# A change to a kernel

A Trainium2 kernel in raw Bass. Each change is traced through the code before it is run; then its result is given, and at the end why.

## The inputs

From the reference program:

~~~python
D_MODEL = 1024
BATCH = 1
SEQ = 256
DEPTH = 1
DEC_BATCH = 1
DEC_SEQ = 1024
PAST_LEN = 128
D_RNN = D_MODEL // 2
N_RNN_HEADS = 8
RNN_HEAD_DIM = D_RNN // N_RNN_HEADS
CONV_RNN_WIDTH = 4
LRU_C = 8.0
D_CONV = D_MODEL // 2
CONV_WIDTH = 31
D_IN = 2 * D_RNN + 2 * D_CONV
N_MEM = 256
N_XHEADS = 4
XHEAD_DIM = D_MODEL // N_XHEADS
N_PEER_HEADS = 8
N_KEYS = 128
N_EXPERTS = N_KEYS * N_KEYS
PEER_TOPK = 16
D_QUERY = 256
D_SUBKEY = D_QUERY // 2
PEER_BLOCK = 128
EPS = 1e-6
kernel_name = "hybrid_rglru_conformer_peer_encoder"
~~~

The reference program's inputs, by name, type and shape:

~~~text
x_prompt: float32 [1, 256, 1024]
x_sample: float32 [1, 1024, 1024]
mem_prompt: float32 [1, 256, 1024]
mem_sample: float32 [1, 256, 1024]
g_mix: float32 [1, 1024]
w_in: float32 [1, 1024, 2048]
conv4_w: float32 [1, 4, 512]
conv4_b: float32 [1, 512]
lru_wa: float32 [1, 2, 8, 64, 64]
lru_ba: float32 [1, 2, 8, 64]
lru_wx: float32 [1, 2, 8, 64, 64]
lru_bx: float32 [1, 2, 8, 64]
lru_lam: float32 [1, 2, 512]
conv31_w: float32 [1, 31, 512]
conv31_b: float32 [1, 512]
conv_ln_g: float32 [1, 512]
conv_ln_b: float32 [1, 512]
g_out_rnn: float32 [1, 512]
g_out_conv: float32 [1, 512]
w_out: float32 [1, 1024, 1024]
g_xattn: float32 [1, 1024]
g_mem: float32 [1, 1024]
w_xq: float32 [1, 1024, 1024]
w_xkv: float32 [1, 1024, 2048]
w_xo: float32 [1, 1024, 1024]
g_peer: float32 [1, 1024]
w_pq: float32 [1, 1024, 2048]
peer_sub_keys: float32 [1, 8, 2, 128, 128]
peer_u: float32 [1, 16384, 1024]
peer_v: float32 [1, 16384, 1024]
g_final: float32 [1024]
~~~

## The kernel

This version passes the check below. Parts that the changes do not touch are left out, as marked.

~~~python
import concourse.bass as bass
from concourse import mybir
from contextlib import ExitStack
P = 128
D = 1024
KD = D // P
SEQ = (256, 1024)
T = sum(SEQ)
NB = T // P
NBG = (SEQ[0] // P, SEQ[1] // P)
NMEM = 256
MB = NMEM // P
# ... lines 13 to 15 left out
PH = 8
NK = 128
TOPK = 16
PICKS = PH * TOPK
# ... lines 20 to 51 left out
ITEM_AT = [("z", i) for i in range(Z_ITEMS)] + B_ITEMS + [(kind, i) for kind in ("w", "pq") for i in range(W_ITEMS)]
FEED = ([("z", i) for i in range(Z_ITEMS)] + [(kind, i) for kind in "kv" for i in range(4)]
        + [("pq", n) for n in range(W_ITEMS)]
        + [("pq", 8), ("pq", 9), ("pq", 10), ("pq", 11), ("w", 0), ("w", 1), ("w", 2), ("pq", 12), ("pq", 13), ("w", 3),
           ("w", 4), ("pq", 14), ("pq", 15), ("w", 5), ("w", 6), ("w", 7)],
# ... lines 57 to 63 stand in the diff
ZW = 64
TURN = 6
TURNS = PICKS / TURN
GROUP = 4
TT = PICKS // GROUP
Q = 4
QP = PICKS // Q
ND = 2
NG = NB - ND
SHARED = ND * P
EI = NK // 2
BATCH = 8
BUILDS = SHARED // BATCH
ROUTED = {w: (2 * w - 2, 2 * w - 1) for w in (3, 4, 5)}
# ... lines 78 to 84 stand in the diff
SECOND = dict(taps=7.5, slice2=(0.8, 1.5, 1.9, 2.6), gain=2.2, norm=4.2, h1=4.6, slice3=(4.8, 5.3, 5.7, 6.3), soft=6.1,
              slice4=(6.7, 7.2, 7.5, 8.1), x2=7.9, norm2=8, tr=8.4, slice5=(8.7, 9.2, 9.6, 10.1),
              slice6=(11.2, 11.7, 12, 13.1), mix=(3.4, 10, 11, 12.9, 14, 15, 16), q=(18, 19, 20, 21))
def paced(n):
    lo = (1.5, 11.3)[n]
    at = lambda turn: lo + 0.57 * (turn - 3)
    return {name: tuple(at(x) for x in turn) if isinstance(turn, tuple) else at(turn) for name, turn in STEADY.items()}
PACED = [paced(0), paced(1)]
def places():
    whole, done, out = sum(LENGTH[kind] for kind, _ in STEPS), 0, []
    for kind, i in STEPS:
        at = done / whole * sum(WINDOW_LENGTH.values())
        for w in sorted(WINDOW_LENGTH):
            if at < WINDOW_LENGTH[w]:
                out.append((w, at / WINDOW_LENGTH[w] * TURNS, kind, i))
                break
            at -= WINDOW_LENGTH[w]
        done += LENGTH[kind]
    return out
# ... lines 104 to 110 stand in the diff
    if n < LENT_FROM:
# ... lines 112 to 118 stand in the diff
V_SLOT = [n % VG for n in range(NG * TT)]
def former(slots, n):
    return max((i for i in range(n) if slots[i] == slots[n]), default=None)
def turns(slots, n):
    return slots[:n + 1].count(slots[n])
# ... lines 124 to 151 left out
class Group:
    def __init__(self, g, sem):
        self.g, self.T, self.nb, self.first = g, SEQ[g], NBG[g], g * NBG[0]
        self.rows = [(self.first + i) * P for i in range(self.nb)] + [T + (2 * g + i) * P for i in range(MB)]
        self.tiles = [(lo, min(BANK, self.T - lo)) for lo in range(0, self.T, BANK)]
# ... lines 157 to 162 left out
        self.out_done, self.out_took = for_group("out_done"), for_group("out_took")
        self.feed, self.slot = FEED[g], FED_SLOT[g]
        self.x_again = [[sem(f"x_again{i}{h}_{g}") for h in range(2)] for i in range(2 * g)]
        self.x1_store = [[sem(f"x1_store{i}{h}_{g}") for h in range(2)] for i in range(2 * g)]
class Again:
    def __init__(self, sem, past):
        self.sem, self.past = sem, past
    def at(self, n):
        return self.past + n
class Attention:
    def __init__(self, xc, ac, bc, turned, scored, logits):
        self.XC, self.AC, self.BC, self.turned, self.scored, self.logits = xc, ac, bc, turned, scored, logits
def build(nc, a):
# ... lines 176 to 183 left out
    h_d = nc.dram_tensor("h_scratch", (NG, P, D), f32).ap()
    ht_d = nc.dram_tensor("ht_scratch", (ND, P, KD, P), f32).ap()
    ctx = ExitStack()
    with ctx:
# ... lines 188 to 196 left out
        CI16 = sb("CI16", PICKS, u32)[:, :]
        IDX = [sb(f"IDX{i}", PICKS, u32)[:, :] for i in range(2)]
        IDXT = [sb(f"IDXT{i}", PICKS, u32)[:, :] for i in range(3)]
        GAT = [sb(f"GAT{i}", PICKS)[:, :] for i in range(2)]
        DOT = [sb(f"DOT{i}", PICKS)[:, :] for i in range(2)]
        ACTS, ACTT = sb("ACTS", PICKS)[:, :], sb("ACTT", P)[:, :]
# ... lines 203 to 206 left out
        ps = ctx.enter_context(nc.psum_tensor("ps", [P, 8 * BANK], f32))
        UR, VR = 0, RU * D
        H_AT = VR + RV * D
        SET_AT = H_AT + 2 * D
        QK_AT = SET_AT + 3 * D
        VO_AT = QK_AT + KD * D
        WP_AT = VO_AT + KD * D
        def cut(at, words):
            assert at + words <= WORDS
            return arena[:, at:at + words]
        def bank(b, n=1):
            return ps[:, b * BANK:(b + n) * BANK]
        u_slot = [cut(UR + r * D, D) for r in range(RU)]
        v_slot = [cut(VR + r * D, D) for r in range(RV)]
        H = [cut(H_AT + i * D, D) for i in range(2)]
        QK, VO = cut(QK_AT, KD * D), cut(VO_AT, KD * D)
        WPA, WPB = cut(WP_AT, KD * D), cut(WP_AT + KD * D, KD * D)
# ... lines 224 to 226 left out
        u_slot += H
        UT = [cut(QK_AT + i * D, D) for i in range(4)]
        VT = [cut(QK_AT + (4 + i) * D, D) for i in range(4)]
        HT = cut(VO_AT, ND * D)
        ht = HT.rearrange("p (k t) -> p k t", k=KD)
# ... lines 232 to 243 stand in the diff
        def tiles_of(b):
            return (first, side, later)[min(b, 2)]
        def score_bank(b, q):
            return bank((4 + q % 2, (0, 2, 3, 0)[q], 6 + q % 2)[min(b, 2)])
# ... lines 248 to 254 stand in the diff
        CAND = AC[:, 2 * TOPK * TOPK:]
        ACC = bank(0, 2)
        m0, m1 = Group(0, sem), Group(1, sem)
        at = [WP_AT]
        def take(words):
            at[0] += words
            return cut(at[0] - words, words)
# ... lines 262 to 270 left out
        m0.WO = u_slot[:RU] + [H[0], cut(VR + 7 * D, D), take(D)]
# ... lines 272 to 276 left out
        m0.RING = [cut(i, 2 * D) for i in (VR, VR + 2 * D, SET_AT + D, VR + 5 * D, GG_AT, GG_AT + 2 * D)]
        m0.xs = [cut(VO_AT + i * D, D) for i in range(4)]
        m0.junk = m0.TS
        m0.SQ = [m0.AF, m0.AB, m0.A2, m0.TQ]
        m0.zbank = lambda n, t: bank(4 + n % 4)
        m0.turn_bank = lambda i: bank((4, 6, 0, 2)[i], 2)
        m0.b_bank = lambda n: bank(2 + n % 2)
        m0.rnn_col = bank(0)[:, 300:302]
        m0.out_bank = lambda b, half: bank(half)
        m0.xtile = lambda b, half: (XC if b == 0 else side.XC)[:, half * BANK:(half + 1) * BANK]
        at[0] = WP_AT
        m1.xp_at, m1.pitch = at[0], SEQ[1] + 3
        m1.XP = [take(SEQ[1] + 3) for _ in range(CH)]
        m1.GG = [take(SEQ[1]) for _ in range(CH)]
        m1.AF, m1.AB, m1.A2 = (take(D) for _ in range(3))
        m1.XR = [take(D) for _ in range(2)]
        XS0, XS1 = take(D), take(D)
        m1.CI = [cut(VO_AT + 4 * D + c * (SEQ[1] + 30), SEQ[1] + 30) for c in range(3)] + [take(SEQ[1] + 30)]
        E2 = take(D)
        m1.gm_at = (VO_AT + 4 * D + 3 * (SEQ[1] + 30), at[0])
        m1.GM = [cut(m1.gm_at[0] + 64 * i, 64) for i in range(14)] + [take(64) for _ in range(2)]
        m1.TH2 = take(256)
        m1.TS = m1.CI[3][:, 0:D]
        m1.HT = QK.rearrange("p (k t) -> p k t", k=KD)
        m1.KV = cut(QK_AT, KD * NMEM)
        m1.MT = [t.rearrange("p (k t) -> p k t", k=4) for t in (E2, XS0)]
        m1.TH, m1.TQ, m1.TX, m1.TB = XC, AC, BC, XS1
        m1.WO = [m1.AF, m1.AB, m1.A2, m1.XR[0], m1.XR[1], H[1], E2, XS1]
        m1.RING = [cut(VO_AT + i * D, 2 * D) for i in (0, 2)]
        m1.xs = [m1.AF, m1.AB, m1.A2]
        m1.junk = m1.XR[0]
        subk = [XS1, m1.TS]
        QPT = [m1.XR[1][:, i * BANK:(i + 1) * BANK] for i in range(2)]
        w_stage = [cut(VO_AT + i * D, D) for i in (4, 5, 6)]
        w_bank = lambda n: bank(4 + n % 2)
        m1.SQ = [m1.AF, m1.AB, m1.A2, m1.TQ]
        m1.zbank = lambda n, t: bank(4 + (2 * n + t) % 4)
        m1.turn_bank = lambda i: bank(6, 2)
        m1.b_bank = lambda n: bank(6 + n % 2)
        m1.rnn_col = bank(5)[:, 320:328]
        m1.out_bank = lambda b, half: bank(6 + half)
        m1.xtile = lambda b, half: (XC if b == 0 else XS0 if b % 2 else H[0])[:, half * BANK:(half + 1) * BANK]
        stage = [BC[:, 0:BANK], BC[:, BANK:], AC[:, BANK:], XS0[:, 0:BANK], XS0[:, BANK:]]
        lent = m1.WO[0:4]
        def index_bank(b):
            return bank((4, 1, 7)[min(b, 2)])[:, 0:P]
        def turned_acts(b):
            return (bank(7) if b >= DENSE_FROM - 1 else bank(6) if b else ACC)[:, 0:P]
        def x2_tile(b):
            return H[0] if b == 0 else XC if b == NG else HT[:, 0:D] if b == NG + 1 else E2
        def sums(b):
            return ACC if b < NG else bank(2 + 2 * (b - NG), 2)
        def nth_final(b):
            return b if b < NG - 1 else NB - 1 if b == NG - 1 else b - 1
        def g_final(b):
            return BC
        groups = (m0, m1)
        def xp4(i):
            g, lo, n = SLICES[i]
            m = groups[g]
            return cut(m.xp_at, CH * m.pitch).rearrange("p (c w) -> p c w", c=CH)[:, :, lo:lo + n]
        def ts4(i):
            g, lo, n = SLICES[i]
            return (AC if i == 1 else groups[g].TS)[:, 0:CH * n].rearrange("p (c w) -> p c w", c=CH)
        def deviations(i):
            return groups[SLICES[i][0]].TH2[:, 0:SLICES[i][2]]
        def stat_bank(i, n):
            return bank((0, 4)[i] + n if i < 2 else 2 + n)
        def conv_col(i):
            return stat_bank(i, 1)[:, 300:300 + SLICES[i][2] // P]
        def conv_rr(i):
            g, lo, n = SLICES[i]
            at = NB + groups[g].first + lo // P
# ... lines 350 to 353 left out
        m1.x_load, m1.w_load, m1.w_past = x_load[0:3], w_load[2:4], [m0.slot.count(2), m0.slot.count(3)]
# ... lines 355 to 399 left out
        x2_store, h2_ready = sem("x2_store"), sem("h2_ready")
        t3_done, h_ready, h_placed, s_done, s_read, ex_in, ex_out = (sem(n) for n in
            ("t3_done", "h_ready", "h_placed", "s_done", "s_read", "ex_in", "ex_out"))
        idx_ready, idx_turned, idxt_ready = (sem(n) for n in ("idx_ready", "idx_turned", "idxt_ready"))
        u_load = [sem(f"u_load{r}") for r in range(RU_ALL)]
        v_load = [sem(f"v_load{r}") for r in range(VG)]
        dot_ready, gelu_ready, a_ready, a_turned, at_ready = (sem(n) for n in
            ("dot_ready", "gelu_ready", "a_ready", "a_turned", "at_ready"))
        z_zero, z_ready, v_used = sem("z_zero"), sem("z_ready"), sem("v_used")
        x2t_load, gf_load, y_added, ss3, y_ready2, y_store = (sem(n) for n in
            ("x2t_load", "gf_load", "y_added", "ss3", "y_ready2", "y_store"))
        hk_ready, hk_store = sem("hk_ready"), sem("hk_store")
        hd_load = [Again(x_load[i], 16 * (1 + len(range(i, m1.nb + MB, 3)))) for i in range(2)]
# ... lines 413 to 417 left out
        dex_in, dex_out, dg_ready, dg_turned, gt_ready = (Again(n, m0.nb + MB) for n in
# ... lines 419 to 422 left out
        vd_done, wm_ready = Again(m0.out_done, 4 * m0.nb), Again(m0.out_took, 4 * m0.nb)
        block = ctx.enter_context(nc.Block())
        @block.sync
        def _(sp):
# ... lines 427 to 432 left out
            def wait_item(m, kind, i):
# ... lines 434 to 436 left out
                elif kind == "w":
                    sp.wait_ge(w_done, 4 * (i + 1))
                elif kind == "pq":
# ... lines 440 to 455 left out
            def gate_tile(m, lo, hi):
                at = m.gm_at[0] if lo == 0 else m.gm_at[1]
                return cut(at, 64 * (hi - lo)).rearrange("p (m n) -> p m n", m=hi - lo)
            def load_wo(m, k):
                sp.dma_start(m.WO[k], a["w_out"][k * P:(k + 1) * P, :]).then_inc(m.wo_load, 16)
            def load_again(m, b):
                for half in range(2):
                    if m.g == 1 and b >= 3:
                        sp.wait_ge(m.x1_store[b % 2][half], 16 * stored(b - 2))
# ... lines 465 to 468 left out
            def store_x1(b):
                for half in range(2):
                    sp.wait_ge(m1.out_took, 4 * b + 3 + half)
                    dst = x1_d[m1.rows[b]:m1.rows[b] + P, half * BANK:(half + 1) * BANK]
                    sp.dma_start(dst, m1.xtile(b, half)).then_inc(m1.x1_store[b % 2][half], 16)
            def flat(x):
                return x.rearrange("p k n -> p (k n)")
            def load_x1(b):
                sp.wait_ge(idxt_ready, b)
                for half in range(2):
                    sp.wait_ge(m1.x1_store[b % 2][half], 16 * stored(b - 2))
                sp.dma_start(XC, x1_d[b * P:(b + 1) * P, :]).then_inc(x1_load, 16)
            def store_x2(b):
                sp.wait_ge(x2_ready, b + 1)
                sp.dma_start(x2_d[b * P:(b + 1) * P, :], tiles_of(b).XC).then_inc(x2_store, 16)
# ... lines 484 to 490 stand in the diff
                    sp.wait_ge(y_store, 16 * b)
# ... lines 492 to 504 stand in the diff
            def load_ut(c):
                if c >= 4:
                    sp.wait_ge(ua_done.sem, ua_done.at(c - 3))
                sp.dma_start(UT[c % 4], a["ut"][c]).then_inc(ut_load[c % 4].sem, 16)
# ... lines 509 to 514 left out
            def store_y(b):
                sp.wait_ge(y_ready2, nth_final(b) + 1)
                sp.dma_start(a["out"][b * P:(b + 1) * P, :], x2_tile(b)).then_inc(y_store, 16)
# ... lines 518 to 546 left out
            sp.wait_ge(m0.out_done, 8)
# ... lines 548 to 573 left out
            for j in range(2, Z_ITEMS + 16):
                load_item(m1, j)
                if j == Z_ITEMS + 5:
                    sp.wait_ge(rnn_summed, 2)
                    sp.wait_ge(h_placed, 1)
# ... lines 579 to 585 left out
            sp.wait_ge(dot_ready, max(n for n in range(2 * PICKS) if U_SLOT[n] == RU + 1) + 1)
# ... lines 587 to 592 left out
            sp.wait_ge(m1.out_done, 4)
            for k in range(4):
                sp.dma_start(lent[k], vo_d[:, 4 + k, :]).then_inc(vo_lent, 16)
            def load_w(j):
# ... lines 597 to 599 left out
                elif j == KD + 3:
# ... lines 601 to 615 left out
            sp.wait_ge(dot_ready, max(n for n in range(2 * PICKS) if U_SLOT[n] == RU) + 1)
            load_x2(0)
# ... lines 618 to 621 left out
            sp.wait_ge(y_store, 16)
# ... lines 623 to 627 left out
            for b in range(2, m1.nb):
                store_x1(b)
                if b + 2 < m1.nb:
                    load_again(m1, b + 2)
            for b in (m1.nb - 2, m1.nb - 1):
                for half in range(2):
                    sp.wait_ge(m1.x1_store[b % 2][half], 16 * stored(b))
            sp.wait_ge(m1.out_done, 4 * m1.nb)
            sp.dma_start(wp[0], wp_d[:, :, 0:D]).then_inc(wp_load, 16)
            sp.dma_start(wp[1], wp_d[:, :, D:2 * D]).then_inc(wp_load, 16)
            load_x2(1)
            for w in ROUTED:
                one, two = ROUTED[w]
                load_x1(one)
# ... lines 642 to 669 stand in the diff
            load_vt(1)
            sp.wait_ge(s_done, Q * NB)
            load_final(4)
            load_h(7)
# ... lines 674 to 677 left out
            for w in WINDOW_LENGTH:
                late = [i for turn, kind, i in steps_in(w) if kind == "chunk" and turn > 5]
                for turn, kind, i in steps_in(w):
                    if kind == "chunk" and i >= 2:
                        load_chunk(i)
                    if kind == "chunk" and i == late[0]:
                        store_y(w - 2)
                        load_x2(w - 1)
            load_x2(NG)
            load_x2(NG + 1)
            store_y(NG)
            store_y(NG + 1)
            store_y(NG - 1)
            sp.wait_ge(y_store, 16 * NB)
        @block.gpsimd
        def _(g):
# ... lines 694 to 706 left out
            def gather_u(b, k):
                n = b * PICKS + k
                if k % QP == 0:
                    g.wait_ge(idx_ready, Q * b + k // QP + 1)
                if n >= RU and former(U_SLOT, n) is not None:
                    g.wait_ge(dot_ready, former(U_SLOT, n) + 1)
                if n == LENT_FROM:
                    g.wait_ge(dot_ready, PICKS)
# ... lines 715 to 720 stand in the diff
                g.indirect_dma_start(out=u_slot[U_SLOT[n]], out_offset=None, in_=a["u"],
                                     in_offset=bass.IndirectOffsetOnAxis(ap=IDX[b][:, k:k + 1], axis=0))\
                 .then_inc(u_load[U_SLOT[n]], 16)
            def gather_v(b, tt):
                group = b * TT + tt
                if tt == 0:
                    g.wait_ge(idxt_ready, b + 1)
# ... lines 728 to 737 left out
            for k in range(PICKS):
# ... lines 739 to 743 left out
            for b in range(2, NG):
# ... lines 745 to 748 left out
            for tt in range(TT):
                gather_v(NG - 1, tt)
        @block.scalar
        def _(act):
            own = [0]
            def link(ins):
                own[0] += 1
                ins.then_inc(act_own, 1)
                act.wait_ge(act_own, own[0])
# ... lines 758 to 762 left out
            def normed(m, i):
                act.wait_ge(m.rstd_ready, i + 1)
                x = m.xs[i % len(m.xs)]
                act.activation(x, x, ACT.Copy, scale=xrs[:, i:i + 1]).then_inc(m.xn_ready, 1)
            def turned(m, i):
                act.wait_ge(m.tr_done, i + 1)
                for k in range(KD):
                    if i < m.nb:
                        dst, g = m.HT[:, k, i * P:(i + 1) * P], col("g_mix", k)
                    else:
                        dst, g = m.MT[k // 4][:, k % 4, (i - m.nb) * P:(i - m.nb + 1) * P], col("g_mem", k)
                    ins = act.activation(dst, m.turn_bank(i)[:, k * P:(k + 1) * P], ACT.Copy, scale=g)
                ins.then_inc(m.ht_ready, 1)
            act.wait_ge(eps_ready, 1)
            for i in range(m0.nb + MB):
# ... lines 778 to 780 left out
            normed(m0, m0.nb + MB - 1)
# ... lines 782 to 785 left out
            def take_job(m, n):
# ... lines 787 to 791 left out
                if job[0] == "gate" and job[1] == "a":
# ... lines 793 to 795 left out
                    elif m.g == 1:
                        act.wait_ge(idx_turned, 2)
                        act.wait_ge(ex_in, 2)
                for t, (lo, size) in enumerate(m.tiles):
                    src = m.zbank(n, t)[:, 0:size]
                    act.wait_ge(m.tile_done, n * len(m.tiles) + t + 1)
                    if job[0] == "z" and job[1] == "x":
                        ins = act.activation(m.XP[job[2]][:, A4 + lo:A4 + lo + size], src, ACT.Copy)
                    elif job[0] == "z" and job[1] == "g":
                        ins = act.activation(m.GG[job[2]][:, lo:lo + size], src, ACT.Gelu_apprx_tanh)
                    elif job[0] == "z":
# ... lines 807 to 828 left out
            def rnn_squares(m, c):
                act.activation(m.SQ[c][:, 0:m.T], m.GG[c], ACT.Square).then_inc(sq_ready, 1)
                act.wait_ge(sq_ready, CH * m.g + c + 1)
                act.activation(m.GG[c], m.GG[c], ACT.Copy, scale=col("g_rnn", c)).then_inc(yg_ready, 1)
            def rnn_roots(m):
                act.wait_ge(rnn_summed, m.g + 1)
                act.activation(rr[:, m.first:m.first + m.nb], m.rnn_col, ACT.Sqrt, bias=eps).then_inc(rnn_rooted, 1)
            def take_a(n):
# ... lines 837 to 842 left out
                act.activation(dst, src, ACT.Copy).then_inc(m0.b_took, 1)
            def take_b(m, n):
# ... lines 845 to 847 left out
                if kind in ("k", "v"):
                    act.activation(m.KV[:, 2 * i * NMEM:(2 * i + 2) * NMEM], src, ACT.Copy).then_inc(m.b_took, 1)
                    return
                scale = 1.0 / 16 if kind == "qk" else 1.0
                if n not in STAGED:
                    act.activation(qk[:, 2 * q:2 * q + 2, i * NMEM:(i + 1) * NMEM], src.rearrange("p (j n) -> p j n", j=2),
                                   ACT.Copy, scale=scale).then_inc(m.b_took, 1)
# ... lines 855 to 859 left out
                act.activation(stage[s], src, ACT.Copy, scale=scale).then_inc(m.b_took, 1)
# ... lines 861 to 866 left out
            def take_w(n):
# ... lines 868 to 874 left out
                act.activation(dst, w_bank(n), ACT.Copy).then_inc(w_took, 1)
# ... lines 876 to 902 left out
            def silu_squares(i):
# ... lines 904 to 906 left out
                for c in range(CH):
                    ins = act.activation(xp4(i)[:, c, :], xp4(i)[:, c, :], ACT.Copy, scale=gain[:, c:c + 1])
# ... lines 909 to 954 left out
            def front_norm(tiles, n):
                act.activation(tiles.AC, tiles.XC, ACT.Square, accum_out=ms)
# ... lines 957 to 959 left out
                act.activation(tiles.AC, tiles.XC, ACT.Copy, scale=rs).then_inc(front_normed, 1)
            def norm1(b):
                if b < 2:
                    act.wait_ge(m0.out_took, 4 * b + 4)
                elif b == 2:
# ... lines 965 to 968 left out
                front_norm(tiles_of(b), 2 * b)
            def softmax(b):
                tiles = tiles_of(b)
                scores = tiles.logits
                act.wait_ge(mx_ready, b + 1)
                for h in range(NH):
                    ins = act.activation(tiles.BC[:, h * NMEM:(h + 1) * NMEM], scores[:, h * NMEM:(h + 1) * NMEM],
                                         ACT.Exp, bias=nmx[:, h:h + 1], accum_out=sme[:, h:h + 1])
                ins.then_inc(p_ready, 1)
            def keep_probs(b):
                tiles = tiles_of(b)
                act.wait_ge(pt_done, b + 1)
                act.activation(tiles.AC, tiles.scored if b < 2 else tiles.turned, ACT.Copy).then_inc(pt_ready, 1)
            def keep_queries(b):
                tiles = tiles_of(b)
                for half in range(2):
                    part = slice(half * BANK, (half + 1) * BANK)
                    act.wait_ge(qa_done, 2 * b + half + 1)
                    act.activation(tiles.AC[:, part], tiles.scored[:, part], ACT.Copy, scale=1.0 / 16).then_inc(qa_ready, 1)
            def keep_values(b):
                tiles = tiles_of(b)
                act.wait_ge(ov_done, b + 1)
                act.activation(tiles.BC, tiles.turned, ACT.Copy).then_inc(ov_ready, 1)
            def take_query(b, q):
# ... lines 993 to 995 left out
                act.activation(QPT[q % 2], query_bank(b), ACT.Copy).then_inc(qp_ready, 1)
            def norm2(b):
                act.wait_ge(x2_ready, b + 1)
                front_norm(tiles_of(b), 2 * b + 1)
            def keep_h(b):
                act.wait_ge(t3_done, b + 1)
                act.activation(H[b], tiles_of(b).scored, ACT.Copy).then_inc(h_ready, 1)
            def place_h():
                act.wait_ge(idx_ready, 2 * Q)
# ... lines 1005 to 1011 stand in the diff
                upto(at["soft"])
                softmax(b)
# ... lines 1014 to 1022 stand in the diff
            def keep_gates(e):
                act.wait_ge(dg_turned.sem, dg_turned.at(e + 1))
                act.activation(GT[e], bank(6 + e)[:, 0:P], ACT.Copy).then_inc(gt_ready.sem, 1)
            def take_built(n):
# ... lines 1027 to 1030 left out
                act.activation(GD[:, :, at:at + BATCH], bank(6 + n % 2).rearrange("p (t i) -> p i t", t=BATCH), ACT.Copy)\
                   .then_inc(g_took.sem, 1)
            def chunk_gelu(c):
# ... lines 1034 to 1036 left out
                act.activation(WD[c % 4], bank(6 + c % 2)[:, 0:SHARED], ACT.Gelu_apprx_tanh)\
                   .then_inc(wg_ready.sem, 1)
            gelus = [0]
            def gelu(b):
# ... lines 1041 to 1045 left out
                act.wait_ge(dot_ready, (b + 1) * PICKS)
                act.activation(ACTS, DOT[b % 2], ACT.Gelu_apprx_tanh).then_inc(gelu_ready, 1)
            def keep_turned(b):
                act.wait_ge(a_turned, b + 1)
                act.activation(ACTT, turned_acts(b), ACT.Copy).then_inc(at_ready, 1)
                act.wait_ge(at_ready, b + 1)
            def spread(n):
# ... lines 1053 to 1059 left out
                turned = ACTT.rearrange("p (g t) -> p g t", g=GROUP)
                act.activation(z[:, :, 31], turned[:, :, tt], ACT.Copy).then_inc(z_ready, 1)
# ... lines 1062 to 1066 left out
            def final(b):
                act.wait_ge(y_added, nth_final(b) + 1)
                act.activation(AC, x2_tile(b), ACT.Square, accum_out=fms)
# ... lines 1070 to 1104 left out
            turned(m1, 0)
            squares(m1, 3)
            norm2(1)
            turned(m1, 1)
            squares(m1, 4)
            normed(m1, 3)
            turned(m1, 2)
# ... lines 1112 to 1115 left out
            turned(m1, 3)
            take_query(1, 1)
            normed(m1, 5)
            turned(m1, 4)
            squares(m1, 6)
            keep_w(0)
            turned(m1, 5)
# ... lines 1123 to 1126 left out
            turned(m1, 6)
# ... lines 1128 to 1130 left out
            turned(m1, 7)
# ... lines 1132 to 1135 left out
            turned(m1, 8)
            take_query(1, 3)
            normed(m1, 9)
            turned(m1, 9)
# ... lines 1140 to 1183 left out
            upto(TURNS)
            for w in ROUTED:
                upto = walker(w)
                upto(1)
# ... lines 1188 to 1193 stand in the diff
                    dense_exp(1)
                    keep_gates(0)
                    keep_gates(1)
                upto(TURNS)
            for w in WINDOW_LENGTH:
# ... lines 1199 to 1201 left out
                for turn, kind, i in steps_in(w):
                    upto(turn)
                    if kind == "build":
# ... lines 1205 to 1208 left out
            final(NG)
            final(NG + 1)
            final(NG - 1)
        @block.vector
        def _(v):
            own = [0]
            def link(ins):
                own[0] += 1
                ins.then_inc(dve_own, 1)
                v.wait_ge(dve_own, own[0])
# ... lines 1219 to 1222 left out
            def evacuate(m, i):
                v.wait_ge(m.tr_done, i + 1)
                src = m.turn_bank(i).rearrange("p (k t) -> p k t", k=KD)
                if i < m.nb:
# ... lines 1227 to 1230 left out
                t = slice((i - m.nb) * P, (i - m.nb + 1) * P)
# ... lines 1232 to 1260 left out
            for i in range(m0.nb, m0.nb + MB):
                evacuate(m0, i)
            reached = [0]
            def ahead(m, n):
                reached[0] = n if m.g else 0
                if m.g == 1 and z_groups(n):
                    dots_to(PICKS + min(PICKS, GROUP * (z_groups(n) + 1)))
# ... lines 1268 to 1296 left out
            def lru(m, c, d, tick):
                n = 2 * c + d
                T = m.T
# ... lines 1300 to 1332 left out
            def conv31(m, lo, hi, tick):
                done = [0] * CH
                for j in range(TAPS31):
                    for c in range(CH):
# ... lines 1337 to 1341 left out
                        else:
                            ins.then_inc(dve_own, 1)
                            own[0] += 1
                            done[c] = own[0]
# ... lines 1346 to 1363 left out
            def mixer(m, tick):
                conv4(m, 0, tick)
                conv4(m, 1, tick)
                dots_to(PICKS)
                keep_index(1)
                for c in range(CH):
# ... lines 1370 to 1374 left out
                    if m.g == 1 and c == 0:
                        dots_to(PICKS)
# ... lines 1377 to 1394 left out
            def roots(i):
                m = groups[SLICES[i][0]]
                if i < 2:
                    v.wait_ge(rnn_rooted, i + 1)
                    v.reciprocal(rr[:, m.first:m.first + m.nb], rr[:, m.first:m.first + m.nb])
                v.wait_ge(srt_ready, i + 1)
                link(v.reciprocal(conv_rr(i), conv_rr(i)))
            def mix_unit(m, b, grp, half):
# ... lines 1403 to 1406 left out
                v.wait_ge(m.out_done, n + 1)
                if grp:
                    v.wait_ge(m.out_took, n - 1)
                i = grp * NB + m.first + b
# ... lines 1411 to 1416 left out
                    mix_unit(m, b, n // 2, n % 2)
            def pick(b, k):
                n = b * PICKS + k
                if k == 0 and b == 0:
# ... lines 1421 to 1428 stand in the diff
                v.wait_ge(u_load[U_SLOT[n]], 16 * turns(U_SLOT, n))
                v.scalar_tensor_tensor(out=u, in0=u, scalar=1.0, in1=h_at(b),
                                       op0=ALU.mult, op1=ALU.mult, accum_out=DOT[b % 2][:, k:k + 1])\
                 .then_inc(dot_ready, 1)
            picked = [0]
            def dots_to(n):
                while picked[0] < n:
                    pick(picked[0] // PICKS, picked[0] % PICKS)
                    picked[0] += 1
            def top16(b, q):
# ... lines 1439 to 1446 stand in the diff
                    v.max(SV[:, m * 16:m * 16 + 8], s)
                v.drain()
                for m, s, w in sets:
                    v.max_index(SI[:, m * 16:m * 16 + 8], SV[:, m * 16:m * 16 + 8], s)
# ... lines 1451 to 1495 left out
            def experts(b, q):
                part = slice(q * QP, (q + 1) * QP)
                both = slice(2 * q * QP, 2 * (q + 1) * QP)
                if q == 0 and b >= 1:
                    v.wait_ge(idxt_ready, b)
# ... lines 1501 to 1515 left out
                if b >= NG:
# ... lines 1517 to 1522 left out
            def gate_in(b):
                v.tensor_tensor(heads(GAT[b]), heads(CV), heads(CV)[:, :, 0:1].to_broadcast([P, PH, TOPK]),
                                ALU.subtract).then_inc(ex_in if b < NG else dex_in.sem, 1)
# ... lines 1526 to 1532 left out
            def dense_gates(e):
                v.wait_ge(dex_out.sem, dex_out.at(e + 1))
                scale_gates(NG + e).then_inc(dg_ready.sem, 1)
                idx = IDXT[NG + e]
# ... lines 1537 to 1596 left out
            def add_attention(b):
                tiles = tiles_of(b)
                v.wait_ge(xo_done, b + 1)
                v.tensor_tensor(tiles.XC, tiles.XC, tiles.scored, ALU.add).then_inc(x2_ready, 1)
# ... lines 1601 to 1629 left out
            def keep_index(b):
                v.wait_ge(idx_turned, b + 1)
                v.tensor_copy(IDXT[b], index_bank(b)).then_inc(idxt_ready, 1)
# ... lines 1633 to 1924 left out
        def _(t):
# ... lines 1926 to 2015 left out
            def w_job(n):
# ... lines 2017 to 2021 left out
                else:
                    t.wait_ge(idxt_ready, 1)
# ... lines 2024 to 2042 left out
            def means(i):
# ... lines 2044 to 2048 left out
                if i >= 2:
                    t.wait_ge(dot_ready, 2 * PICKS)
# ... lines 2051 to 2094 left out
            def mix_out(m, b):
# ... lines 2096 to 2101 left out
                if m.g == 1 and b == 1:
                    t.wait_ge(m.wo_load, 16 * (KD + 4))
                    t.wait_ge(idxt_ready, 3)
# ... lines 2105 to 2110 left out
            def mix_unit(m, b, grp, half):
# ... lines 2112 to 2118 left out
                ins.then_inc(m.out_done, 1)
            def accumulate(n):
                b, tt = n // TT, n % TT
                if tt == 0:
                    turn_acts(b)
                    t.wait_ge(idxt_ready, b + 1)
# ... lines 2125 to 2142 left out
            def turn_acts(b):
                t.wait_ge(a_ready, b + 1)
                if b < 2:
                    t.wait_ge(idxt_ready, b + 2)
                if b >= DENSE_FROM - 1:
                    t.wait_ge(idxt_ready, NB)
# ... lines 2149 to 2156 left out
            def transposes(dst, src):
                for k in range(KD):
                    ins = t.transpose(dst[:, k * P:(k + 1) * P], src[:, k * P:(k + 1) * P], ident[:, :])
                return ins
# ... lines 2161 to 2168 left out
            def turn_x(b):
                tiles = tiles_of(b)
                t.wait_ge(front_normed, 2 * b + 1)
                if b >= 2:
                    t.wait_ge(idxt_ready, b)
                transposes(tiles.turned, tiles.AC).then_inc(front_turned, 1)
            def queries(b):
                tiles = tiles_of(b)
                t.wait_ge(h1_ready, b + 1)
                t.wait_ge(qk_load, 16)
                for c in range(KD):
                    for k in range(KD):
                        ins = t.matmul(tiles.scored[:, c * P:(c + 1) * P], qk[:, k, c * P:(c + 1) * P],
                                       tiles.BC[:, k * P:(k + 1) * P], start=k == 0, stop=k == KD - 1)
                    if c % 4 == 3:
                        ins.then_inc(qa_done, 1)
            def logits(b):
                tiles = tiles_of(b)
                t.wait_ge(m0.b_took, 4)
                for h in range(NH):
                    if h % 2 == 0:
                        t.wait_ge(qa_ready, 2 * b + h // 2 + 1)
                    for j in range(2):
                        c = 2 * h + j
                        ins = t.matmul(tiles.turned[:, h * NMEM:(h + 1) * NMEM], tiles.AC[:, c * P:(c + 1) * P],
                                       m0.KV[:, c * NMEM:(c + 1) * NMEM], start=j == 0, stop=j == 1)
                ins.then_inc(sc_done, 1)
            def weigh(b):
                tiles = tiles_of(b)
                t.wait_ge(m0.b_took, len(A_JOBS))
                t.wait_ge(pt_ready, b + 1)
                for c in range(KD):
                    for half in range(MB):
                        j = c // 2 * MB + half
                        ins = t.matmul(tiles.turned[:, c * P:(c + 1) * P], m0.V[:, half, c * P:(c + 1) * P],
                                       tiles.AC[:, j * P:(j + 1) * P], start=half == 0, stop=half == MB - 1)
                ins.then_inc(ov_done, 1)
            def project(b):
                tiles = tiles_of(b)
                t.wait_ge(ov_ready, b + 1)
                t.wait_ge(vo_load, 16)
                for half in range(2):
                    product(xo_done if half else None, tiles.scored[:, half * BANK:(half + 1) * BANK], tiles.BC, rows(vo), half)
            def query(b, q):
# ... lines 2213 to 2216 left out
                for i in range(2):
                    w = item(m0, "pq", W_ITEMS * b + 2 * q + i)
                    for c in range(2):
                        at = (2 * i + c) * P
                        for k in range(KD):
                            ins = t.matmul(query_bank(b)[:, at:at + P], w[:, c * D + k * P:c * D + (k + 1) * P],
                                           tiles_of(b).BC[:, k * P:(k + 1) * P], start=k == 0, stop=k == KD - 1)
# ... lines 2224 to 2239 left out
            def scores(b, half):
                tiles = tiles_of(b)
# ... lines 2242 to 2244 left out
                product(sc_done if half else None, tiles.scored[:, half * BANK:(half + 1) * BANK], tiles.BC, rows(qk), half)
            def turn_probs(b):
                tiles = tiles_of(b)
                t.wait_ge(pn_ready, b + 1)
                transposes(tiles.scored if b < 2 else tiles.turned, tiles.BC).then_inc(pt_done, 1)
            def attended(b, half):
                tiles = tiles_of(b)
# ... lines 2252 to 2257 left out
                product(xo_done if half else None, tiles.scored[:, half * BANK:(half + 1) * BANK], tiles.AC, w, half)
            def turn_x2(b):
                tiles = tiles_of(b)
                t.wait_ge(front_normed, 2 * b + 2)
                transposes(tiles.turned, tiles.AC).then_inc(front_turned, 1)
# ... lines 2263 to 2275 stand in the diff
                upto(at["sc"][0])
                scores(b, 0)
                upto(at["sc"][1])
                scores(b, 1)
# ... lines 2280 to 2287 left out
                if b < NG:
                    turn_h(b)
            def score(b, q):
                tiles = tiles_of(b)
                if q == 0:
# ... lines 2293 to 2298 stand in the diff
            def score_streamed(b, half):
                if half:
                    t.wait_ge(s_read, Q * b + 2)
                for k in range(KD):
                    j = half * KD + k
                    t.wait_ge(wst_load[j % 4], 16 * (j // 4 + 1))
                    for q in range(2):
                        ins = t.matmul(score_bank(b, q), BC[:, k * P:(k + 1) * P], lent[j % 4][:, q * BANK:(q + 1) * BANK],
# ... lines 2307 to 2311 left out
            def turn_gates(e):
                t.wait_ge(dg_ready.sem, dg_ready.at(e + 1))
                t.wait_ge(idxt_ready, NB)
                t.transpose(bank(6 + e)[:, 0:P], GAT[NG + e], ident[:, :]).then_inc(dg_turned.sem, 1)
            def build_gates(n):
# ... lines 2317 to 2323 left out
                for i in range(BATCH):
                    ins = t.matmul(bank(6 + n % 2)[:, i * EI:(i + 1) * EI], OJ[n % 2][:, i * NK:(i + 1) * NK],
# ... lines 2326 to 2328 left out
            def dense_dots(c):
# ... lines 2330 to 2336 left out
                for k in range(KD):
                    ins = t.matmul(bank(6 + c % 2)[:, 0:SHARED], UT[c % 4][:, k * P:(k + 1) * P],
# ... lines 2339 to 2341 left out
            def dense_sums(c):
                t.wait_ge(wm_ready.sem, wm_ready.at(c + 1))
                t.wait_ge(vt_load[c % 4].sem, vt_load[c % 4].at(16 * (c // 4 + 1)))
                for e in range(ND):
                    for half in range(2):
                        ins = t.matmul(bank(2 + 2 * e + half), WD[c % 4][:, e * P:(e + 1) * P],
# ... lines 2348 to 2356 left out
            for i in range(m0.nb):
                turn_block(m0, i)
            t.wait_ge(m0.ht_ready, m0.nb)
            for n in range(len(JOBS)):
                if n < MB:
                    turn_block(m0, m0.nb + n)
                z_job(m0, n)
            t.wait_ge(m0.ht_ready, m0.nb + MB)
# ... lines 2365 to 2414 left out
            t.wait_ge(m1.ht_ready, m1.nb + MB)
# ... lines 2416 to 2572 left out
~~~

## The check

Each version is built for the chip and then run in the instruction-level simulator with its race detector on. The run must end, and the outputs must be finite and agree with the reference within bounds. A version can fail by a data race, a semaphore race, a deadlock, NaN or inf, wrong values, a read of memory that it has not written, or a refusal by the build. The simulator fills memory that was never written with NaN and refuses most reads of bytes that still belong to an earlier tile.

## Change 1, to the kernel above

~~~diff
--- before.py
+++ after.py
@@ -57,7 +57,7 @@
         [("z", i) for i in range(Z_ITEMS)] + B_ITEMS)
 FED_SLOT = ([j % 4 for j in range(16)] + [(0, 1, 4, 5)[n % 4] for n in range(3 * W_ITEMS)],
             [j % 2 for j in range(Z_ITEMS + len(B_ITEMS))])
-RU, RU_LENT, RU_ALL = 5, 7, 8
+RU, RU_ALL = 5, 7
 RV = 8
 VG = RV // 4
 ZN = 4
@@ -78,7 +78,7 @@
 DENSE_FROM = 6
 STEPS = [step for half in range(2) for step in
          [("build", half * BUILDS + n) for n in range(BUILDS)] + [("chunk", half * EI + n) for n in range(EI)]]
-LENGTH = {"build": 2.6, "chunk": 7.0}
+LENGTH = {"build": 4.2, "chunk": 7.5}
 WINDOW_LENGTH = {6: 320, 7: 320, 8: 140}
 STEADY = dict(norm=3, sc=(4, 5), soft=6, xo=(7.5, 8.5), x2=9.5, tr=10.5, q=(11.5, 12.5, 14, 16),
               top=(12.5, 14.5, 16.5, 18.5), cand=(13, 15, 17, 19), expert=(13.5, 15.5, 17.5, 19.5))
@@ -104,7 +104,7 @@
 PLACES = places()
 def steps_in(w):
     return [(turn, kind, i) for window, turn, kind, i in PLACES if window == w]
-WIDE_U = DENSE_FROM * PICKS
+WIDE_U = 3 * PICKS
 LENT_FROM, LENT_TO = PICKS + 4, PICKS + 72
 def u_ring(n):
     own = list(range(RU))
@@ -112,7 +112,7 @@
         return own
     if n < 2 * PICKS:
         return own + [RU, RU + 1] if n < LENT_TO else own + [RU]
-    return own if n < WIDE_U else own + [RU_ALL - 1]
+    return own if n < WIDE_U else own + [RU, RU + 1]
 U_SLOT = []
 for _n in range(NG * PICKS):
     U_SLOT.append(min(u_ring(_n), key=lambda s: max((i for i in range(_n) if U_SLOT[i] == s), default=-1)))
@@ -232,12 +232,12 @@
         WD = [cut(VO_AT + 2 * D + i * SHARED, SHARED) for i in range(4)]
         OJ = [cut(VO_AT + (3 + i) * D, BATCH * NK) for i in range(2)]
         OI = [cut(VO_AT + 5 * D + i * BATCH * EI, BATCH * EI) for i in range(2)]
-        u_slot += [cut(VO_AT + 6 * D, D)]
         IT, JT, GT = ([cut(VO_AT + 7 * D + (ND * n + e) * P, P) for e in range(ND)] for n in range(3))
         IU = cut(VO_AT + 7 * D + 3 * ND * P, P).bitcast(u32)
         keys = cut(VO_AT + 7 * D + 3 * ND * P + P, NK)
         GD = cut(WP_AT, EI * SHARED).rearrange("p (i t) -> p i t", i=EI)
         XC, AC, BC = (cut(SET_AT + i * D, D) for i in range(3))
+        HS = [cut(VO_AT + 6 * D, D), XC]
         first = Attention(XC, AC, BC, bank(4, 2), bank(6, 2), bank(4, 2))
         side = Attention(*(cut(VR + i * D, D) for i in (4, 5, 6)), bank(0, 2), bank(2, 2), bank(0, 2))
         later = Attention(XC, AC, BC, bank(6, 2), bank(6, 2), bank(6, 2))
@@ -248,7 +248,7 @@
         def query_bank(b):
             return bank((7, 1)[b])
         def h_at(b):
-            return H[b % 2] if b == 0 or b >= 4 else bank(2 if b % 2 else 4, 2)
+            return H[0] if b == 0 else HS[b % 2] if b >= DENSE_FROM else bank(2 if b % 2 else 4, 2)
         SV, SIF = XC[:, 0:256], XC[:, 256:512]
         CV, I0, I1, E0 = (XC[:, 512 + i * 128:640 + i * 128] for i in range(4))
         HI = E0.bitcast(u32)
@@ -484,7 +484,7 @@
             def load_x2(b):
                 sp.wait_ge(x2_store, 16 * (b + 1))
                 if b == NG:
-                    sp.wait_ge(idxt_ready, NB)
+                    sp.wait_ge(dot_ready, NG * PICKS)
                 elif b > NG:
                     sp.wait_ge(ua_done.sem, ua_done.at(NK))
                 elif b >= 2:
@@ -492,13 +492,15 @@
                 sp.dma_start(x2_tile(b), x2_d[b * P:(b + 1) * P, :])\
                   .then_inc(last_load.sem if b == NB - 1 else x2t_load, 16)
             def store_h(b):
-                sp.wait_ge(hk_ready, b - 3)
+                sp.wait_ge(hk_ready, b - 4)
                 sp.dma_start(h_d[b], AC).then_inc(hk_store, 16)
             def load_h(b):
-                sp.wait_ge(hk_store, 16 * (b - 3))
-                if b >= 6:
-                    sp.wait_ge(dot_ready, (b - 1) * PICKS)
-                sp.dma_start(H[b % 2], h_d[b]).then_inc(hd_load[b % 2].sem, 16)
+                sp.wait_ge(hk_store, 16 * (b - 4))
+                if b == 5:
+                    sp.wait_ge(y_store, 16 * 3)
+                elif b == 7:
+                    sp.wait_ge(idxt_ready, NB)
+                sp.dma_start(E2 if b == 5 else HS[b % 2], h_d[b]).then_inc(hd_load[b // 7].sem, 16)
             def store_ht(b):
                 sp.wait_ge(h2_ready, b + 1)
                 sp.dma_start(ht_d[b - NG], BC.rearrange("p (k t) -> p k t", k=KD)).then_inc(ht_store.sem, 16)
@@ -642,28 +644,30 @@
                 sp.wait_ge(s_done, Q * one)
                 load_final(w - 2)
                 store_y(w - 2)
-                load_x2(w - 1)
+                if w == 4:
+                    load_h(5)
+                else:
+                    load_x2(w - 1)
                 store_x2(one)
+                if w == 4:
+                    store_h(one)
+                    sp.wait_ge(h_placed, 2)
+                    load_x2(w - 1)
                 if w == 5:
                     store_ht(one)
-                    load_h(6)
-                else:
-                    store_h(one)
                 load_x1(two)
                 store_x2(two)
                 if w == 5:
                     store_ht(two)
                 else:
                     store_h(two)
-                if w == 3:
-                    load_h(4)
-                    load_h(5)
             sp.wait_ge(xo_done, NB)
             load_ut(0)
             load_ut(1)
             for e in range(ND):
                 sp.wait_ge(ht_store.sem, ht_store.at(16 * ND))
                 sp.dma_start(ht[:, :, e * P:(e + 1) * P], ht_d[e]).then_inc(ht_load.sem, 16)
+            load_h(6)
             load_ut(2)
             load_vt(0)
             load_ut(3)
@@ -715,6 +719,10 @@
                 if n == LENT_FROM + 1:
                     g.wait_ge(h_placed, 1)
                 if n == WIDE_U:
+                    for half in range(2):
+                        g.wait_ge(m1.x1_store[0][half], 16 * (m1.nb // 2 - 1))
+                    g.wait_ge(m1.out_done, 4 * m1.nb)
+                if n == DENSE_FROM * PICKS:
                     g.wait_ge(xo_done, NB)
                     g.iota(keys, pattern=[[1, NK]], base=0, channel_multiplier=0,
                            allow_small_or_imprecise_dtypes=True).then_inc(keys_ready.sem, 1)
@@ -1005,7 +1013,7 @@
                 act.activation(h_at(1), H[1], ACT.Copy).then_inc(h_placed, 1)
             def keep_h2(b):
                 act.wait_ge(t3_done, b + 1)
-                act.activation(AC, bank(4, 2), ACT.Copy).then_inc(hk_ready, 1)
+                act.activation(AC, tiles_of(b).turned, ACT.Copy).then_inc(hk_ready, 1)
             def attend(b, upto, at):
                 upto(at["norm"])
                 norm1(b)
@@ -1014,9 +1022,13 @@
                 keep_probs(b)
                 upto(at["x2"])
                 norm2(b)
-                if b < NG:
+                if 5 <= b < NG:
                     upto(at["tr"])
                     keep_h2(b)
+            def place_h5():
+                act.wait_ge(hd_load[0].sem, hd_load[0].at(16))
+                act.wait_ge(dot_ready, 4 * PICKS)
+                act.activation(h_at(5), E2, ACT.Copy).then_inc(h_placed, 1)
             def dense_exp(e):
                 act.wait_ge(dex_in.sem, dex_in.at(e + 1))
                 act.activation(GAT[NG + e], GAT[NG + e], ACT.Exp).then_inc(dex_out.sem, 1)
@@ -1188,6 +1200,8 @@
                 final(w - 2)
                 for b, at in zip(ROUTED[w], PACED):
                     attend(b, upto, at)
+                    if b == 6:
+                        place_h5()
                 if w == 5:
                     upto(PACED[1]["expert"][3])
                     dense_exp(0)
@@ -1421,8 +1435,10 @@
                     v.wait_ge(h_ready, 1)
                 elif k == 0 and b == 1:
                     v.wait_ge(h_placed, 1)
-                elif k == 0 and b >= 4:
-                    v.wait_ge(hd_load[b % 2].sem, hd_load[b % 2].at(16 * (b // 2 - 1)))
+                elif k == 0 and b == 5:
+                    v.wait_ge(h_placed, 2)
+                elif k == 0 and b >= DENSE_FROM:
+                    v.wait_ge(hd_load[b // 7].sem, hd_load[b // 7].at(16 if b == 7 else 32))
                 elif k == 0:
                     v.wait_ge(t3_done, b + 1)
                 u = u_slot[U_SLOT[n]]
@@ -1439,8 +1455,8 @@
                 v.wait_ge(s_done, Q * b + (q + 1))
                 if q == 0:
                     v.wait_ge(x2_store, 16 * (b + 1))
-                if q == 0 and 4 <= b < NG:
-                    v.wait_ge(hk_store, 16 * (b - 3))
+                if q == 0 and 5 <= b < NG:
+                    v.wait_ge(hk_store, 16 * (b - 4))
                 src = score_bank(b, q)
                 sets = [(4 * q + j, src[:, j * NK:(j + 1) * NK], AC[:, j * NK:(j + 1) * NK]) for j in range(4)]
                 for m, s, _ in sets:
@@ -2263,13 +2279,11 @@
             def turn_h(b):
                 tiles = tiles_of(b)
                 t.wait_ge(h2_ready, b + 1)
-                if b >= 2:
-                    t.wait_ge(dot_ready, (min(b, 4) - 1) * PICKS)
-                if b >= 5:
-                    t.wait_ge(hk_ready, b - 4)
+                if 2 <= b < 5:
+                    t.wait_ge(dot_ready, (b - 1) * PICKS)
                 if b == 3:
                     t.wait_ge(srt_ready, len(SLICES))
-                transposes(bank(4, 2) if b >= 4 else h_at(b) if b >= 2 else tiles.scored, tiles.BC).then_inc(t3_done, 1)
+                transposes(h_at(b) if 2 <= b < 5 else tiles.turned, tiles.BC).then_inc(t3_done, 1)
             def attend(b, upto, at):
                 upto(at["norm"])
                 turn_x(b)
@@ -2293,6 +2307,8 @@
                     t.wait_ge(wp_load, 32)
                 if q == 0 and b >= NG:
                     t.wait_ge(h2_ready, b + 1)
+                if q == 0 and 5 <= b < NG:
+                    t.wait_ge(hk_ready, b - 4)
                 if q >= 2:
                     t.wait_ge(s_read, Q * b + q - 1)
                 product(s_done, score_bank(b, q), tiles.BC, rows(wp[q // 2]), q % 2)
~~~

### Trace

1. Hunks in order.
 - `RU_LENT` goes and `RU_ALL` becomes 7, so there are seven `u_load` semaphores.
 - `LENGTH` changes, so `PLACES` moves.
 - `WIDE_U` becomes 384, and the wide ring gains slots 5 and 6.
 - The u slot at VO_AT+6D becomes `HS[0]`; `HS[1]` is XC.
 - `h_at`: H[0] for b=0, PSUM for 1..5, HS for 6 and 7.
 - `load_x2(NG)` waits on dots. `store_h` and `load_h` are renumbered, with block 5 going through E2.
 - The SP windows are reordered. gpsimd gains waits at 384.
 - ACT's `keep_h2` reads banks 6-7, and `place_h5` is new.
 - Waits change in `pick`, `top16`, `turn_h` and `score`.

2. Is the u ring in bounds? `u_slot` is RU=5 arena cuts, then `u_slot += H`: H[0]=5, H[1]=6. The ring returns `own + [RU, RU + 1]`, so the greatest index is 6 and `u_load[6]` exists. `turns` counts each slot's gathers up to and including n, so the sums 16·turns hold. `RU_LENT` appears in no printed line; omitted lines are not judged.

3. Are H[0] and H[1] free at n=384? Users of H[0]: h of block 0, x2 of block 0, and m1's xtile for local blocks 2, 4, 6. Users of H[1] outside the u ring: `keep_h(1)`, `place_h` and m1.WO[5].
 The new wait is `x1_store[0][half]` ≥ 16·(8//2−1)=48. The printed loop `for b in range(2, m1.nb): store_x1(b)` puts three increments (2, 4, 6) on the even semaphore, making 48. A store of local block 0 would spoil the count, but that block sits in XC and is used there; none is printed. `m1.out_done` ≥ 32 closes the WO[5] reads. Slots 5 and 6 also wait on `former(...)` through dot_ready.

4. Can that wait block gpsimd for ever? Block 3's gathers first need `idx_ready` ≥ 13, which comes from q turns 18-21 of SECOND. The last mix turn there is 16. The mixing needs no gather of block 3, so there is no cycle.

5. Banks. h_at(2)=4-5, h_at(3)=2-3, h_at(4)=4-5, h_at(5)=2-3. `turn_h(4)` waits dot_ready ≥ 384, after the dots of block 2 that read 4-5. `turn_h(3)` waits 256. Blocks 2 to 4 reach `t3_done, b + 1` in `pick`; block 4 needs 5, and turn_h(4) is the fifth increment.
 For 5 to 7, `turn_h` writes tiles.turned, which is banks 6-7. Does it overwrite unread x2 transposes? It waits `h2_ready, b + 1`, set once BC has been made from them. Does score overwrite h before ACT copies it? `score_bank` is 6+q%2, and the new `hk_ready` ≥ b−4 at q=0 gives 1, 2, 3 for 5, 6, 7; keep_h2 runs exactly for those. The PSUM page says different engines on one bank collide; these are ordered.

6. AC. keep_h2 writes it after t3_done, hence after turn_x2 has read it on PE. `store_h` waits hk_ready 1, 2, 3. `top16` at q=0 waits hk_store 16, 32, 48 before its AC writes. Block 4 no longer stores, and its top16 no longer waits; its s_done follows the PE reads of AC.

7. Block 5's route. Window 3: SP runs `store_h(5)` as `two`. Window 4: `store_y(2)`, then `load_h(5)` waits hk_store ≥ 16 and y_store ≥ 48. Stores of y for 0, 1, 2 make 48, so E2's old tile has left. The load adds 16 to hd_load[0]. ACT waits `hd_load[0].at(16)` and dot_ready ≥ 512, so the dots of block 3 no longer read banks 2-3. It copies E2 into 2-3 and h_placed becomes 2. E2 is refilled only after `sp.wait_ge(h_placed, 2)`, and `pick(5,0)` waits for 2.

8. Is window 4 a cycle? SP waits for ACT's place_h5, which follows attend(6). Before that wait SP has issued x1(6), y(2), h(5), x2(6) and h(6). The vector's top16(6) needs x2_store 112 and hk_store 32; both stores are already issued. ACT's attend(6) needs t3_done 7, from PE, which needs h2_ready only. Nothing in attend(6) needs x1(7). The dots of block 3 are also what `gelu(3)` needs. No cycle appears.

9. E2 and GD. m1's takes before E2 sum to 4108+4096+3072+2048+2048+1054=16426 words past WP_AT. GD and the wp halves end at 16384, so h in E2 is clear of them.

10. Blocks 6 and 7. `load_h(6)` runs after xo_done ≥ 10, so vo in VO_AT+6D is no longer read. OI ends at 6D and IT starts at 7D, so nothing else lies there. hd_load[0] reaches 32, which `pick(6)` waits for.
 `load_h(7)` into XC waits idxt_ready ≥ 10. XC holds SV, SIF, CV, I0 and E0, the scratch of experts. The index turn follows experts on the vector engine; gate_in's place and the body of scale_gates are partly left out. load_h(7) uses hd_load[1] at 16, matching `16 if b == 7`.
 Reuse of XC by `load_x2(NG)` now waits dot_ready ≥ 1024, after the last read by pick(7).

11. Does SP's wait for idxt_ready 10 stall anything that produces it? load_ut(0..3) and load_vt(0), (1) come earlier. `turn_acts` for b≥5 and `turn_gates` already wait for 10 on PE, so block 9's index does not depend on the chunk loads after it.

12. dense_sums write banks 2-5 while h(5) may sit in 2-3? They wait wm_ready. PE's `accumulate` of block 5 goes through a_ready, whose gelu waits dot_ready ≥ 768. The printed code does not show PE's order of accumulate and chunks in window 6, but wm_ready is a vector result of the dense window, after pick(5). The Vector queue is FIFO, by the Trainium skill's PSUM page.

13. Timings. Total is 2·(32·4.2+64·7.5)=1228.8. The first builds end at 85.3 of 320, turn 5.69. So `late[0]` in window 6 is chunk 0, where before it was about chunk 3. SP then does store_y(4) and load_x2(5) before load_chunk(2). Chunks 0 and 1 were loaded beforehand, and ACT's final belongs to the head of the window. In window 7 the second builds end near turn 10.35, so late[0]=64; window 8 has late chunks. The list is never empty. The vector's turn for final(4) is left out; only a place after chunk 2 could hang.

14. Operands. The ACT write of PSUM is fp32. The vector reads one SBUF and one PSUM tensor for b 1..5, and two SBUF tensors from partition 0 for 6 and 7. Both are legal.

15. No fault is found. The riskiest access is place_h5's write of banks 2-3, closed by `act.wait_ge(dot_ready, 4 * PICKS)`. Next is XC taking h(7), closed by `sp.wait_ge(idxt_ready, NB)`, with hidden lines around gate_in. A pass is expected; a race around XC or a hang in window 6 remains the doubt.

Verdict before the run: it passes the check (chance of passing: 80 in 100).

### Result

The version failed with a data race.

~~~text
PsumBankConflict: PSUM bank conflict (core 0): DVE READ(ps) and the earlier PE WRITE(ps) both use PSUM bank 4, partitions 0-31, and nothing orders them: the earlier instruction is PE instruction #544 and engine DVE is only synchronized with PE instructions through #540.
Prior Instruction I-19038 :  PE Matmult out=[dt.float32@ps_set+2432:[[4096, 128], [1, 128]]] in=[dt.float32@ident_set:[[128, 128], [1, 128]], dt.float32@arena_set+17792:[[52840, 128], [1, 128]]] start_tensor_calc=True stop_tensor_calc=True is_transpose=True tile_size=(128, 128) tile_position=(0, 0) 
Current Instruction I-11372 : DVE Max wait:S[x2_store]>=16 out=[dt.float32@arena_set+15360:[[52840, 128], [1, 8]]] in=[dt.float32@ps_set+2048:[[4096, 128], [1, 128]]] 
~~~

## Trying a fix

The DVE `Max` reads offset 2048, 2048/512 = bank 4: `score_bank(0, 0)` in `top16`. The PE write at 2432 is bank 4, column 384, a transpose from 17792. With SET_AT = 15360, BC starts at 17408, so this is k = 3 of `turn_h(0)`. DVE is synchronized through PE #540 only; the transpose is #544, likely issued after the scores. The changed line replaced `tiles.scored` by `tiles.turned` for blocks 0 and 1 too. They coincide in `later` (banks 6-7), but `first` has them in 6-7 and 4-5, `side` in 2-3 and 0-1. `keep_h` still reads `scored`, so its values would be wrong as well. The repair returns blocks 0 and 1 to `scored`; an added wait alone would leave `keep_h` on the wrong banks. `keep_h2` runs only for 5 to 7 and needs no mend.

~~~diff
--- before.py
+++ after.py
@@ -2284,5 +2284,5 @@
                 if b == 3:
                     t.wait_ge(srt_ready, len(SLICES))
-                transposes(h_at(b) if 2 <= b < 5 else tiles.turned, tiles.BC).then_inc(t3_done, 1)
+                transposes(h_at(b) if 2 <= b < 5 else tiles.scored, tiles.BC).then_inc(t3_done, 1)
             def attend(b, upto, at):
                 upto(at["norm"])
~~~

Block 0 transposes into banks 6-7 and block 1 into banks 2-3 again, where `keep_h` reads them, as in the passing version. Blocks 5 to 7 keep banks 6-7 because `later` names the same pair for `turned` and `scored`, so no count or space total moves. The risk is a second fault in later blocks that the early stop hid: h(7) in XC, `place_h5`, or the moved chunks in window 6. The printed waits appear to cover these. Chance of passing: 80 in 100.

The patched version passed the check.

The run confirms that `tiles.scored` ends the conflict and leaves values within bounds; it does not separate the race from the wrong-bank copy in `keep_h`, and the patched version was not run on a chip. The patch cures the fault, adds no wait and gives up no part of the change meant for blocks 2 to 7. The other hunks passed together, and none was tested alone.

## Why change 1 failed

The rule is the PSUM page's of the Trainium skill: a TensorE write and a VectorE read of one bank and quadrant must be ordered. Before the change, separate banks protected block 0: h went to 6-7 while its scores lay in 4 and 5, so `turn_h` needed no wait for the reads of those scores. A chip is not safe from the fault: where the two accesses meet at the same time, the page gives `PSUM_COLLISION` and wrong data.

The trace in hindsight. Step 5 went wrong. It says "For 5 to 7, `turn_h` writes tiles.turned, which is banks 6-7" and takes the `else` branch as belonging to those blocks alone. The condition `2 <= b < 5` also sends blocks 0 and 1 there, and no step ran them.

The three `Attention` lines, printed in the diff as context, were enough to find it together with `tiles_of` and `score_bank`: trying b = 0 gives banks 4-5, where `score_bank` puts that block's scores.

Step 3's list of the users of H[0] is also incomplete: `m0.WO = u_slot[:RU] + [H[0], ...` makes it `m0.WO[5]` as well. That omission had no part in this failure.

Step 15's "No fault is found" falls with it. Its two doubts, a race around XC and a hang in window 6, stand in code that the patched version shares; neither showed in its run.

To carry over. When a merged conditional swaps one buffer alias for another, evaluate its `else` branch for every index that reaches it, the first blocks included, and match each result with the reader's alias and the other users of those PSUM banks.
